# A change to a kernel

A Trainium2 kernel in raw Bass. Each change is traced through the code before it is run; then its result is given, and at the end why.

## The inputs

From the reference program:

~~~python
D_MODEL = 2048
BATCH = 1
SEQ = 256
DEPTH = 1
MEM_LEN = 256
EPS = 1e-6
D_FF = 5504
RW_HEADS = 16
RW_HEAD_DIM = 64
RW_WIDTH = RW_HEADS * RW_HEAD_DIM
RW_DECAY_LORA = 64
RW_ICLR_LORA = 64
RW_GATE_LORA = 160
RW_GN_EPS = 64e-5
RW_SPLITS = (RW_WIDTH, RW_WIDTH, RW_WIDTH, RW_DECAY_LORA, RW_ICLR_LORA, RW_GATE_LORA)
RW_COLS = 3 * RW_WIDTH + RW_DECAY_LORA + RW_ICLR_LORA + RW_GATE_LORA
NSA_HEADS = 16
NSA_KV_GROUPS = 4
NSA_HPG = NSA_HEADS // NSA_KV_GROUPS
NSA_HEAD_DIM = 64
NSA_WIDTH = NSA_HEADS * NSA_HEAD_DIM
NSA_KV_WIDTH = NSA_KV_GROUPS * NSA_HEAD_DIM
NSA_SPLITS = (NSA_WIDTH, NSA_KV_WIDTH, NSA_KV_WIDTH, NSA_KV_WIDTH, NSA_KV_WIDTH, NSA_KV_WIDTH, NSA_KV_WIDTH, 3 * NSA_HEADS)
NSA_COLS = NSA_WIDTH + 6 * NSA_KV_WIDTH + 3 * NSA_HEADS
CMP_BLOCK = 32
CMP_STRIDE = 16
CMP_HIDDEN = 128
SEL_BLOCK = 64
SEL_TOPK = 16
WINDOW = 512
Q_BLOCK = 128
FORCE_BONUS = 1000.0
ROPE_THETA = 500000.0
ROPE_DIM = NSA_HEAD_DIM // 4
MIX_WIDTH = RW_WIDTH + NSA_WIDTH
~~~

The reference program's inputs, by name, type and shape:

~~~text
x: float32 [1, 256, 2048]
mem: float32 [1, 256, 2048]
ffn1_pre_g: float32 [2048]
ffn1_w_gate: float32 [2048, 5504]
ffn1_w_up: float32 [2048, 5504]
ffn1_w_down: float32 [5504, 2048]
ffn1_post_g: float32 [2048]
mix_pre_g: float32 [2048]
w_in: float32 [2048, 5968]
rw_mu: float32 [3360]
rw_w0: float32 [1024]
rw_w_up: float32 [64, 1024]
rw_a0: float32 [1024]
rw_a_up: float32 [64, 1024]
rw_g_up: float32 [160, 1024]
rw_k_k: float32 [1024]
rw_k_a: float32 [1024]
rw_r_k: float32 [16, 64]
rw_ln_w: float32 [1024]
rw_ln_b: float32 [1024]
cmp_pe_k: float32 [32, 64]
cmp_w1_k: float32 [2048, 128]
cmp_w2_k: float32 [128, 64]
cmp_pe_v: float32 [32, 64]
cmp_w1_v: float32 [2048, 128]
cmp_w2_v: float32 [128, 64]
w_out: float32 [2048, 2048]
mix_post_g: float32 [2048]
mem_pre_g: float32 [2048]
mem_norm_g: float32 [2048]
mem_w_q: float32 [2048, 512]
mem_w_kv: float32 [2048, 1024]
mem_w_o: float32 [512, 2048]
mem_post_g: float32 [2048]
ffn2_pre_g: float32 [2048]
ffn2_w_gate: float32 [2048, 5504]
ffn2_w_up: float32 [2048, 5504]
ffn2_w_down: float32 [5504, 2048]
ffn2_post_g: float32 [2048]
~~~

## The kernel

This version passes the check below. Parts that the changes do not touch are left out, as marked.

~~~python
from contextlib import ExitStack
import numpy as np
import concourse.bass as bass
from concourse import mybir
F32 = mybir.dt.float32
F32R = mybir.dt.float32r
ALU = mybir.AluOpType
ACT = mybir.ActivationFunctionType
AX = mybir.AxisListType
P = 128
D = 2048
S = 256
TT = S // P
DK = D // P
FF = 5504
FK = FF // P
NCH = 512
# ... lines 18 to 22 left out
C = 64
# ... lines 24 to 26 left out
HD = 64
G = 4
# ... lines 29 to 33 left out
ROPE_H = 8
# ... lines 35 to 38 left out
RING = 4
SLAB = 2 * NCH
# ... lines 41 to 43 left out
PAIR = 2 * (DK // 2)
DOWN = (FK + 1) // 2
S_KV = 0
S_GU1 = S_KV + PAIR
S_DN1 = S_GU1 + FFN_PAIRS * PAIR
S_IN = S_DN1 + 4 * DOWN
S_OUT = S_IN + 6 * PAIR
S_MQ = S_OUT + 2 * PAIR
S_MO = S_MQ + PAIR // 2
S_GU2 = S_MO + 8
S_DN2 = S_GU2 + FFN_PAIRS * PAIR
# ... lines 55 to 57 left out
for _name, _n in (("mem", 16), ("ffn1", 16), ("mix", 16), ("mattn", 16), ("ffn2", 16), ("pe_k", 16), ("pe_v", 16),
# ... lines 59 to 61 left out
NCOLS = _at
# ... lines 63 to 108 left out
def mixing(nc, e):
    g_ = e
    (raw, ps, ident, cols, h) = (g_[n] for n in ("raw", "ps", "ident", "cols", "h"))
    (x_hi, x_lo, mc, rkv, yN, lora, nf, shb, dif, fst, w1, w2, vblk) = (g_[n] for n in (
        "x_hi", "x_lo", "mc", "rkv", "yN", "lora", "nf", "shb", "dif", "fst", "w1", "w2", "vblk"))
    (kdup, kc2, hid, hb, hidrep, qn, qr, kk2, vv, qnT, qrT, kT, p0, p1, pc, pcT, vbg, pT0, pT1, kcT, kcg, qrot, rt, gates,
     gg, sm, smc) = (g_[n] for n in (
         "kdup", "kc2", "hid", "hb", "hidrep", "qn", "qr", "kk2", "vv", "qnT", "qrT", "kT", "p0", "p1", "pc", "pcT", "vbg",
         "pT0", "pT1", "kcT", "kcg", "qrot", "rt", "gates", "gg", "sm", "smc"))
    (kkT, aT, wT, yR, wa_up, g_up, sq8, nrm, bZ, kZ, vZ, kkZ, Am, Zm, Ym, VtZ, KtZ, BtZ, Xm, Pd, iP, Bm, kp, tmp, rt_, Vt,
     Qb, Qk, Sc, SZ, Wc, Uc, UZ, Pe, vq, Sp, rtn, kkd, bon, Pn) = (g_[n] for n in (
# ... lines 120 to 126 stand in the diff
     y_hi_ready, y_lo_ready, Y_BASE, y_b) = (g_[n] for n in (
         "feat_rows", "feat_turned", "feat_T", "shifted", "mc_in", "w1_in", "loraw_in", "y_copied", "y_squared",
         "h_ready", "slab_used", "y_hi_ready", "y_lo_ready", "Y_BASE", "y_b"))
    V, A, T = nc.vector, nc.scalar, nc.tensor
    NS0 = S_IN + 3 * PAIR
    TL0 = S_IN + 5 * PAIR
    LEVELS = (2, 4, 8, 16, 32)
    DECAY = -float(np.exp(-0.5))
    cmp_add = msk("cmp_add").rearrange("p (t n) -> p t n", t=TT)
    cmp_mul = msk("cmp_mul").rearrange("p (t n) -> p t n", t=TT)
    cos = msk("cos").rearrange("p (t n) -> p t n", t=TT)
# ... lines 138 to 144 left out
    def pool_fn(pool):
# ... lines 146 to 148 left out
        for n, off in enumerate((OFF_KC, OFF_VC)):
            for tt in range(TT):
                src = nf[:, tt, off:off + G * HD].rearrange("p (g d) -> p g d", g=G).unsqueeze(2)
                v = G_.tensor_copy(kdup[:, n, tt], bc(src, [P, G, 2, HD]))
# ... lines 153 to 168 left out
    def turn(blocks):
        for m in range(blocks):
            w = P if m < 2 or blocks == 4 else 32
            for tt in range(TT):
                t = T.transpose(ps[0:w, 4 + m // 2, (m % 2) * S + tt * P:(m % 2) * S + (tt + 1) * P],
                                fst[:, tt, m * P:m * P + w], ident[:, :])
# ... lines 175 to 179 left out
    def in_pe(pe):
        with pe.Fori(0, 3) as i:
            for k in range(PAIR):
# ... lines 183 to 185 left out
                slab_products(pe, S_IN, i, PAIR, k, x_hi, x_lo, (2 * m, 2 * m + 1), NCH, 2 * (k // 8), m == 0, m == 7,
# ... lines 187 to 194 left out
        with pe.Fori(0, 2) as i:
# ... lines 196 to 199 left out
                slab_products(pe, NS0, i, PAIR, k, x_hi, x_lo, (2 * m, 2 * m + 1), NCH, 2 * (k // 8), m == 0, m == 7)
            pe.wait_ge(feat_rows, i * 2 + 7 + CREDIT)
        chunk_products(pe, TL0, None, 0, 0, NCH, 0)
        pe.wait_ge(feat_rows, 10 + CREDIT)
        chunk_products(pe, TL0, None, 0, 8, TAIL_IN, 2)
    def in_act(act):
        def rows(dst, bank0, w=NCH):
            for tt in range(TT):
                a = A.activation(dst(tt), ps[:, bank0 + tt, 0:w], ACT.Copy)
            a.then_inc(feat_rows, 1)
        def turned():
# ... lines 211 to 218 stand in the diff
                    act.wait_ge(feat_turned, i * 2 + CREDIT)
                    rows(lambda tt: fst[:, tt, :], 0)
            act.wait_ge(feat_turned, i * 2 + 1 + CREDIT)
            act.wait_ge(shifted, i * 2 + CREDIT)
            turned()
            used(act, S_IN, i, PAIR, PAIR - 1)
            rows(lambda tt: fst[:, tt, :], 2)
# ... lines 226 to 231 stand in the diff
                if k == 11:
                    used(act, NS0, i, PAIR, 7)
                    rows(lambda tt: nf[:, tt, bass.ds(i * (2 * NCH), NCH)], 0)
            used(act, NS0, i, PAIR, PAIR - 1)
            rows(lambda tt: nf[:, tt, bass.ds(i * (2 * NCH) + NCH, NCH)], 2)
        for k in range(PAIR):
            split_hi(act, TL0, None, 0, k, SLAB if k < 8 else 2 * TAIL_IN)
            if k == 11:
                used(act, TL0, None, 0, 7)
                rows(lambda tt: nf[:, tt, 4 * NCH:5 * NCH], 0)
        used(act, TL0, None, 0, PAIR - 1)
        for tt in range(TT):
# ... lines 244 to 250 left out
        A.activation(shb[0:32, 2, 1:S + 1], ps[0:32, 5, 0:S], ACT.Copy).then_inc(feat_T, 1)
    MU = COLS["mu"]
    def shift(dst, mu0, q, n):
        V.tensor_tensor(dif[0:q, 0:n, :], shb[0:q, 0:n, 0:S], shb[0:q, 0:n, 1:S + 1], ALU.subtract)
        settle()
        mu = cols[0:q, bass.ds(mu0, n)].unsqueeze(2)
        V.tensor_tensor(dif[0:q, 0:n, :], dif[0:q, 0:n, :], bc(mu, [q, n, S]), ALU.mult)
        settle()
        return V.tensor_tensor(dst, dif[0:q, 0:n, :], shb[0:q, 0:n, 1:S + 1], ALU.add)
    def in_dve(dve):
# ... lines 261 to 272 stand in the diff
        for k in range(PAIR):
            split_lo(dve, TL0, None, 0, k, SLAB if k < 8 else 2 * TAIL_IN)
    def in_last_shift(dve):
        dve.wait_ge(feat_T, 7 + CREDIT)
        shift(lora[:, 0:2, :], MU + 24, P, 2)
        settle()
        V.tensor_tensor(dif[0:32, 0, :], shb[0:32, 2, 0:S], shb[0:32, 2, 1:S + 1], ALU.subtract)
        settle()
        V.scalar_tensor_tensor(out=lora[0:32, 2, :], in0=dif[0:32, 0, :], scalar=cols[0:32, MU + 26:MU + 27],
                               in1=shb[0:32, 2, 1:S + 1], op0=ALU.mult, op1=ALU.add).then_inc(shifted, 1)
# ... lines 283 to 293 left out
    def pre_pe(pe):
        pe.wait_ge(sig("c_dup"), 1)
        for n in range(2):
            for g in range(G):
                for tt in range(TT):
                    t = T.transpose(ps[:, 6 * n + g // 2, (g % 2) * S + tt * P:(g % 2) * S + (tt + 1) * P],
                                    kdup[:, n, tt, g].rearrange("p a d -> p (a d)"), ident[:, :])
# ... lines 301 to 340 left out
    def pre_dve(dve):
# ... lines 342 to 344 left out
        V.tensor_copy(kc2[:, :, G, 0:32:2], cols[:, COLS["pe_k"]:COLS["pe_k"] + 32].rearrange("p (n j) -> p n j", n=2)
                      ).then_inc(sig("c_pe"), 1)
        in_last_shift(dve)
        for tt in range(TT):
            for kind in ("q", "k"):
                if kind == "q":
# ... lines 351 to 353 left out
                    cs, sn = (bc(a[:, tt].unsqueeze(1), [P, 16, ROPE_H]) for a in (cos, sin))
                    views = [(x1, x2, o1, o2, [rt[:, m, 0:16, :] for m in range(4)])]
                else:
# ... lines 357 to 361 left out
                    cs, sn = (bc(a[:, tt].unsqueeze(1), [P, 4, ROPE_H]) for a in (cos, sin))
                for x1, x2, o1, o2, tb in views:
                    settle()
                    V.tensor_tensor(tb[0], x1, cs, ALU.mult)
                    V.tensor_tensor(tb[1], x2, sn, ALU.mult)
                    V.tensor_tensor(tb[2], x2, cs, ALU.mult)
# ... lines 368 to 397 left out
    def nsa_pool(pool):
        def rows(n):
# ... lines 400 to 402 left out
            for b, off in enumerate((OFF_KS, OFF_KW)):
# ... lines 404 to 406 left out
        def values(n):
            for b, off in enumerate((OFF_VS, OFF_VW)):
# ... lines 409 to 423 left out
        with pool.Fori(1, G) as n:
# ... lines 425 to 430 left out
    def nsa_pe(pe):
        def turn_rows(n):
            pe.wait_ge(sig("g_rows"), n + 1)
            for src, b in ((qn, 0), (qr, 1)):
                for j in range(2):
                    for tt in range(TT):
                        T.transpose(ps[:, b, j * S + tt * P:j * S + (tt + 1) * P],
                                    src[:, tt, 2 * j:2 * j + 2, :].rearrange("p a d -> p (a d)"), ident[:, :])
            for b in range(2):
                for tt in range(TT):
                    t = T.transpose(ps[:, 2, b * S + tt * P:b * S + (tt + 1) * P],
                                    kk2[:, b, tt].rearrange("p a d -> p (a d)"), ident[:, :])
            t.then_inc(sig("g_turned"), 1)
        def scores(b):
            for p in range(2):
                r = slice(64 * p, 64 * p + 64)
# ... lines 447 to 455 left out
        def turn_probs(n, b):
            pe.wait_ge(sig("g_probs"), n * 2 + b + 1)
            if b == 0:
                pe.wait_ge(sig("g_o_out"), n + CREDIT)
                for tt in range(TT):
                    T.transpose(ps[:, 7, tt * P:(tt + 1) * P], pc[:, tt].rearrange("p a n -> p (a n)"), ident[:, :])
            for j in range(2):
                for p in range(2):
                    T.transpose(ps[:, 4 + j, p * S:p * S + P], p0[:, b, 2 * p + j, :], ident[:, :])
                    T.transpose(ps[:, 4 + j, p * S + P:(p + 1) * S], p1[:, b, 2 * p + j, 0:P], ident[:, :])
                    t = T.transpose(ps[:, 6, (2 * j + p) * P:(2 * j + p + 1) * P], p1[:, b, 2 * p + j, P:S], ident[:, :])
            t.then_inc(sig("g_p_turned"), 1)
        def outputs(n, b):
# ... lines 469 to 475 left out
            for j in range(2):
                for p in range(2):
                    r = slice(64 * p, 64 * p + 64)
# ... lines 479 to 504 left out
        with pe.Fori(0, G - 1) as n:
            group(n)
        group(G - 1, last=True)
    def nsa_act(act):
# ... lines 509 to 541 left out
        with act.Fori(0, G - 1) as n:
            group(n)
        group(G - 1, last=True)
    def nsa_dve(dve):
# ... lines 546 to 602 left out
        with dve.Fori(0, G - 1) as n:
            group(n)
        group(G - 1, last=True)
    def hsum(src, dst):
        for j in range(RW_T):
            m = T.matmul(dst, msk("hsel")[:, 16 * j:16 * j + 16], src[:, j, :], start=j == 0, stop=j == RW_T - 1)
        return m
    def hspread(src, bank0):
        for j in range(RW_T):
            m = T.matmul(ps[:, bank0 + j // 2, (j % 2) * S:(j % 2 + 1) * S], msk("hselT")[0:16, P * j:P * (j + 1)], src,
# ... lines 613 to 635 left out
    HALVES = (slice(0, C), slice(C, P))
# ... lines 637 to 643 left out
    def prepare(eng, n, keys_ready=None):
# ... lines 645 to 648 left out
        ka = bc(cols[:, bass.ds(n * 2 + COLS["k_a"], 2)].unsqueeze(2), [P, 2, S])
        rk = bc(cols[:, bass.ds(n * 2 + COLS["r_k"], 2)].unsqueeze(2), [P, 2, S])
# ... lines 651 to 686 left out
        for p, rr in enumerate(HALVES):
            cs = slice(p * C, (p + 1) * C)
# ... lines 689 to 691 left out
            eng.tensor_tensor(bZ[rr, :, cs], blk4(tmp[rr]), blk4(iP[rr]), ALU.mult)
            x = eng.tensor_tensor(kZ[rr, :, cs], blk4(kp[rr]), blk4(iP[rr]), ALU.mult)
# ... lines 694 to 699 left out
    def rec_pool(pool):
        with pool.Fori(1, RW_T // 2) as n:
# ... lines 702 to 705 left out
    def rec_pe(pe):
        with pe.Fori(0, RW_T // 2) as i:
# ... lines 708 to 725 left out
            def turn(src, n):
# ... lines 727 to 731 left out
                for u in range(8):
                    t = T.transpose(ps[:, 4 + u // 4, (u % 4) * P:(u % 4 + 1) * P], src[:, u, :], ident[:, :])
# ... lines 734 to 736 left out
            for n in range(len(LEVELS)):
                for g in range(2):
# ... lines 739 to 743 left out
                    for u in range(4 * g, 4 * g + 4):
                        m = T.transpose(ps[:, 6 + g, (u % 4) * P:(u % 4 + 1) * P], Xm[:, u, :], ident[:, :])
# ... lines 746 to 756 left out
            for c in range(NC):
                for j in range(2):
                    u, js = j * NC + c, slice(j * C, (j + 1) * C)
# ... lines 760 to 766 left out
                if c < NC - 1:
                    for j in range(2):
                        u, js = j * NC + c, slice(j * C, (j + 1) * C)
# ... lines 770 to 810 left out
    def rec_act(act):
        with act.Fori(0, RW_T // 2) as i:
# ... lines 813 to 816 left out
            for p, r in enumerate(HALVES):
# ... lines 818 to 821 left out
            for n in range(len(LEVELS)):
# ... lines 823 to 825 left out
                if 1 <= n <= 3:
                    act.wait_ge(sig("r_turned"), i * 3 + n)
                    if n == 1:
                        for p, r in enumerate(HALVES):
                            A.activation(Vt[r, :, :], banks(4, 2, P)[r, :, p * C:(p + 1) * C], ACT.Copy)
                    A.activation((VtZ, KtZ, BtZ)[n - 1][:, :, :], banks(4, 2, P), ACT.Copy).then_inc(sig("r_t"), 1)
            for c in range(NC):
                act.wait_ge(sig("r_Uc"), i * NC + c + 1)
                act.wait_ge(sig("r_y"), i * NC + c + CREDIT)
                for p, r in enumerate(HALVES):
# ... lines 836 to 847 left out
    def rec_dve(dve):
        masks2 = [bc(msk(f"up{b}").unsqueeze(1), [P, 4, C]) for b in LEVELS]
        eye = bc(ident[:, :].unsqueeze(1), [P, 4, P])
        def step(i, last=False):
# ... lines 852 to 887 left out
            for c in range(NC):
# ... lines 889 to 894 left out
                if c < NC - 1:
# ... lines 896 to 906 left out
                    for p, rr in enumerate(HALVES):
                        x = V.tensor_copy(SZ[rr, :, p * C:(p + 1) * C], Sc[rr, :, :])
                    x.then_inc(sig("r_SZ"), 1)
        with dve.Fori(0, RW_T // 2 - 1) as i:
# ... lines 911 to 930 left out
        for n, src in enumerate((yR, yN)):
            dve.wait_ge(y_hi_ready, n + 1)
            ks = slice(n * RW_T, (n + 1) * RW_T)
            V.tensor_tensor(x_lo[:, ks, :], src[:, :, :], x_hi[:, ks, :].bitcast(F32), ALU.subtract).then_inc(y_lo_ready, 1)
    def out_pe(pe):
        b = Y_BASE["mix"]
        pe.wait_ge(y_lo_ready, 2)
        with pe.Fori(0, 2) as i:
# ... lines 939 to 942 left out
    def out_act(act):
        root_tables()
        with act.Fori(0, 2) as i:
            for k in range(PAIR):
                split_hi(act, S_OUT, i, PAIR, k, SLAB)
                if k == 13:
                    square_y(act, y_b, Y_BASE["mix"], i, 0)
            square_y(act, y_b, Y_BASE["mix"], i, 1)
    def out_dve(dve):
        with dve.Fori(0, 2) as i:
            for k in range(PAIR):
                split_lo(dve, S_OUT, i, PAIR, k, SLAB)
# ... lines 955 to 978 left out
        nsa_dve(dve)
        kk_dve(dve)
        rec_dve(dve)
        out_dve(dve)
    return {"pe": pe_fn, "act": act_fn, "dve": dve_fn, "pool": pool_fn}
def memory_attention(nc, e):
    (ps, ident, qs, mqT, mp, mpT, memKT, memV, stat, x_hi, x_lo, y_b) = (e[n] for n in (
        "ps", "ident", "qs", "mqT", "mp", "mpT", "memKT", "memV", "stat", "x_hi", "x_lo", "y_b"))
    (sig, split_hi, split_lo, slab_products, chunk_products, used, square_y, copy_y, y_copied, y_squared, Y_BASE) = (
        e[n] for n in ("sig", "split_hi", "split_lo", "slab_products", "chunk_products", "used", "square_y", "copy_y",
# ... lines 989 to 994 stand in the diff
        chunk_products(pe, S_MQ, None, 0, 0, NCH, 0, fresh=3)
        pe.wait_ge(sig("mq_rows"), 1)
        for a in range(MH):
            for tt in range(TT):
                t = T.transpose(ps[:, 2 + a // 2, (a % 2) * S + tt * P:(a % 2) * S + (tt + 1) * P],
                                qs[:, tt, a * P:(a + 1) * P], ident[:, :])
        t.then_inc(sig("mq_turned"), 1)
        pe.wait_ge(sig("mq_T"), 1)
        for tt in range(TT):
            for a in range(MH):
# ... lines 1005 to 1008 left out
        for a in range(MH):
            for kb in range(2):
                for tt in range(TT):
                    t = T.transpose(ps[:, a, kb * S + tt * P:kb * S + (tt + 1) * P], mp[:, tt, a, kb * P:(kb + 1) * P],
                                    ident[:, :])
        t.then_inc(sig("m_turned"), 1)
        pe.wait_ge(sig("m_pT"), 1)
        for a in range(MH):
            for kb in range(2):
                m = T.matmul(ps[:, 4 + a // 2, (a % 2) * S:(a % 2 + 1) * S], memV[:, kb, a * P:(a + 1) * P],
                             mpT[:, a, kb, :], start=kb == 0, stop=kb == 1)
        m.then_inc(sig("m_o"), 1)
        pe.wait_ge(sig("m_o_lo"), 1)
        b = Y_BASE["mem"]
        for c in range(4):
            if c >= 2:
                pe.wait_ge(y_copied, b + c - 1 + CREDIT)
# ... lines 1026 to 1032 stand in the diff
            a = A.activation(qs[:, tt, :], ps[:, tt, :], ACT.Copy)
        a.then_inc(sig("mq_rows"), 1)
        act.wait_ge(sig("mq_turned"), 1)
        A.activation(mqT[:, :, :], banks(2, 2, S), ACT.Copy).then_inc(sig("mq_T"), 1)
        act.wait_ge(sig("m_max"), 1)
        for tt in range(TT):
            for n in range(MH):
                c = 34 + 4 * tt + n
                a = A.activation(mp[:, tt, n, :], ps[:, 4 + 2 * tt + n // 2, (n % 2) * S:(n % 2 + 1) * S], ACT.Exp,
                                 scale=SCALE, bias=stat[:, c:c + 1], accum_out=stat[:, c + 8:c + 9])
        a.then_inc(sig("m_exp"), 1)
        act.wait_ge(sig("m_turned"), 1)
        A.activation(mpT[:, :, :, :].rearrange("p a k t -> p (a k) t"), banks(0, 4, S), ACT.Copy).then_inc(sig("m_pT"), 1)
        act.wait_ge(sig("m_o"), 1)
        A.activation(x_hi[:, 0:MH, :], banks(4, 2, S), ACT.Copy).then_inc(sig("m_o_hi"), 1)
        e["root_tables"]()
        for k in range(8):
            split_hi(act, S_MO, None, 0, k, SLAB)
# ... lines 1051 to 1057 stand in the diff
        V.drain()
        V.tensor_scalar(stat[:, 34:42], stat[:, 50:58], -SCALE, None, ALU.mult).then_inc(sig("m_max"), 1)
        dve.wait_ge(sig("m_exp"), 1)
        V.reciprocal(stat[:, 50:58], stat[:, 42:50])
        V.drain()
        v = mp[:, :, :, :].rearrange("p t a n -> p (t a) n")
        V.tensor_tensor(v, v, bc(stat[:, 50:58].unsqueeze(2), [P, 8, S]), ALU.mult).then_inc(sig("m_probs"), 1)
        dve.wait_ge(sig("m_o_hi"), 1)
        V.tensor_tensor(x_lo[:, 0:MH, :], banks(4, 2, S), x_hi[:, 0:MH, :].bitcast(F32),
                        ALU.subtract).then_inc(sig("m_o_lo"), 1)
        for k in range(8):
            split_lo(dve, S_MO, None, 0, k, SLAB)
# ... lines 1070 to 1080 left out
def build(nc, A, out):
    with ExitStack() as ctx:
# ... lines 1083 to 1095 left out
        raw = keep("raw", [P, RING, SLAB])
        w_hi = keep("w_hi", [P, RING, SLAB], F32R)
        w_lo = keep("w_lo", [P, RING, SLAB], F32R)
        h = keep("h", [P, TT, D])
        memKT = keep("memKT", [P, MH, S])
        memV = keep("memV", [P, TT, MEM_W])
        ident = keep("ident", [P, P])
        cols = keep("cols", [P, NCOLS])
# ... lines 1104 to 1107 left out
        BIG = o
# ... lines 1109 to 1112 left out
        gain = at("gain", [P, D], BIG + 88064)
        y_x = at("y_x", [P, TT, D], XT)
        y_b = at("y_b", [P, TT, D], BIG)
        y_last = at("y_last", [P, TT, NCH], BIG + 96256)
        xn = at("xn", [P, TT, D], BIG + 46592)
        mem_sb = at("mem_sb", [P, TT, D], BIG + 62976)
        k_rows = at("k_rows", [P, TT, MEM_W], BIG)
        W0 = 4 * RING * SLAB
# ... lines 1121 to 1163 left out
        aT = at("aT", [P, RW_T, S], 8 * RING * SLAB)
        wT = at("wT", [P, RW_T, S], 8 * RING * SLAB + 8192)
# ... lines 1166 to 1210 left out
        slab_in = [sem(f"slab_in{n}") for n in range(RING)]
# ... lines 1212 to 1214 left out
        x_in, mem_in = sem("x_in"), [sem(f"mem_in{k}") for k in range(4)]
        ident_in, cols_in = sem("ident_in"), sem("cols_in")
        mc_in, w1_in, loraw_in, gain_in = sem("mc_in"), sem("w1_in"), sem("loraw_in"), sem("gain_in")
        out_done = sem("out_done")
# ... lines 1219 to 1222 left out
        x_turned = sem("x_turned")
# ... lines 1224 to 1232 left out
        h_ready = sem("h_ready")
# ... lines 1234 to 1243 left out
        def col(name, n=0, w=1):
            return cols[:, COLS[name] + n:COLS[name] + n + w]
# ... lines 1246 to 1248 left out
        def load_slab(sp, s0, reg, step, k, src, width):
            s = s0 + k
            shift = 0 if reg is None else reg * step
            if reg is not None or s >= RING:
                sp.wait_ge(lo_ready, shift + (s - RING + 1))
            sp.dma_start(raw[:, s % RING, 0:width], src).then_inc(slab_in[s % RING], 16)
        def split_hi(act, s0, reg, step, k, width):
            s = s0 + k
            act.wait_ge(slab_in[s % RING],
                        16 * (s // RING + 1) + (0 if reg is None else reg * (16 * step // RING)))
            if reg is not None or s >= RING:
                act.wait_ge(slab_used, (0 if reg is None else reg * step) + (s - RING + 1))
            nc.scalar.activation(w_hi[:, s % RING, 0:width], raw[:, s % RING, 0:width], ACT.Copy).then_inc(hi_ready, 1)
        def split_lo(dve, s0, reg, step, k, width):
            s = s0 + k
            dve.wait_ge(hi_ready, (0 if reg is None else reg * step) + s + 1)
            nc.vector.tensor_tensor(w_lo[:, s % RING, 0:width], raw[:, s % RING, 0:width],
                                    w_hi[:, s % RING, 0:width].bitcast(F32), ALU.subtract).then_inc(lo_ready, 1)
        def slab_products(pe, s0, reg, step, k, hi, lo, kts, width, bank, first, last, fresh=None):
# ... lines 1268 to 1271 left out
            for n, kt in enumerate(kts):
                wh = w_hi[:, s % RING, n * width:(n + 1) * width]
                wl = w_lo[:, s % RING, n * width:(n + 1) * width]
                for tt in range(TT):
                    acc = ps[:, bank + tt, 0:width]
                    xh = hi[:, kt, tt * P:(tt + 1) * P]
                    begin, finish = first and n == 0, last and n == len(kts) - 1
                    nc.tensor.matmul(acc, xh, wh, start=begin, stop=False)
                    nc.tensor.matmul(acc, xh, wl, start=False, stop=False)
                    mm = nc.tensor.matmul(acc, lo[:, kt, tt * P:(tt + 1) * P], wh, start=False, stop=finish)
            mm.then_inc(slab_used, 1)
        def used(eng, s0, reg, step, k):
            eng.wait_ge(slab_used, (0 if reg is None else reg * step) + s0 + k + 1)
        def chunk_products(pe, s0, reg, step, k0, width, bank, fresh=None):
            for m in range(DK // 2):
                slab_products(pe, s0, reg, step, k0 + m, x_hi, x_lo, (2 * m, 2 * m + 1), width, bank,
# ... lines 1288 to 1294 stand in the diff
                nc.scalar.activation(xn[:, tt, cs], src[:, tt, cs], ACT.Square,
# ... lines 1296 to 1308 stand in the diff
            nc.vector.tensor_scalar(stat[:, 4:6], stat[:, 10:12], 1.0 / D, EPS, ALU.mult, ALU.add).then_inc(ms_ready, 1)
            dve.wait_ge(root_ready, n + 1)
            nc.vector.reciprocal(stat[:, 6:8], stat[:, 8:10])
            nc.vector.drain()
            for q in range(4):
                for tt in range(TT):
# ... lines 1315 to 1321 stand in the diff
                                               scalar=col(gname, kt), in1=x_hi[:, kt, :].bitcast(F32),
                                               op0=ALU.mult, op1=ALU.subtract).then_inc(x_lo_ready, 1)
        def norm_pe(pe, n):
            for b in range(DK // 2):
                if b >= 6:
                    pe.wait_ge(x_lo_ready, DK * n + 2 * (b - 5))
                for m in range(2):
                    for tt in range(TT):
                        pe.wait_ge(xn_ready, 8 * n + 2 * (b // 2) + tt + 1)
                        t = nc.tensor.transpose(ps[:, N_BANKS[b % 6], m * S + tt * P:m * S + (tt + 1) * P],
                                                xn[:, tt, (2 * b + m) * P:(2 * b + m + 1) * P], ident[:, :])
                t.then_inc(x_turned, 1)
# ... lines 1334 to 1346 left out
        def scale_y(pool, m, y):
            pool.wait_ge(gain_in, 16 * (m + 1))
            for k in range(3):
                pool.wait_ge(y_squared, 4 * m + k + 1)
                for tt in range(TT):
                    c = slice(k * NCH, (k + 1) * NCH)
                    x = nc.gpsimd.tensor_tensor(y[:, tt, c], y[:, tt, c], gain[:, c], ALU.mult)
                x.then_inc(y_scaled, 1)
        def post_norm_dve(dve, m, y, half):
# ... lines 1356 to 1361 left out
            nc.vector.tensor_scalar(stat[:, 26:28], stat[:, 24:26], 1.0 / D, EPS, ALU.mult, ALU.add).then_inc(y_ms, 1)
# ... lines 1363 to 1368 left out
            for tt in range(TT):
                r = stat[:, 32 + tt:33 + tt]
                for src, c in ((y[:, tt, 0:2 * NCH], slice(0, 2 * NCH)), (y[:, tt, 2 * NCH:3 * NCH], slice(2 * NCH, 3 * NCH)),
                               (y_last[:, tt, :], slice(3 * NCH, 4 * NCH))):
                    v = nc.vector.scalar_tensor_tensor(out=h[:, tt, c], in0=src, scalar=r, in1=h[:, tt, c],
                                                       op0=ALU.mult, op1=ALU.add)
                    if c.start != 2 * NCH:
                        v.then_inc(h_ready, 1)
            nc.vector.drain()
        def root_tables():
            nc.scalar.activation(stat[:, 60:61], cols[:, 0:1], ACT.Square)
# ... lines 1380 to 1384 left out
        def from_residual(act, m):
            return lambda k: act.wait_ge(h_ready, 4 * m + k + 1)
# ... lines 1387 to 1399 left out
                pe.wait_ge(prod_ready, n + b)
            for k in range(PAIR // 2):
                slab_products(pe, s0, reg, PAIR, 8 + k, x_hi, x_lo, (2 * k, 2 * k + 1), width, 2, k == 0, k == 7)
        def turn_prod(pe, f, n, blocks):
            b = FFN_PAIRS * f
            pe.wait_ge(prod_ready, n + b)
            pe.wait_ge(hT_lo_ready, n + (b - 1) + CREDIT)
            for tt in range(TT):
                for m in range(blocks):
                    t = nc.tensor.transpose(ps[:, 4 + tt, m * P:(m + 1) * P], prod[:, tt, m * P:(m + 1) * P], ident[:, :])
# ... lines 1410 to 1416 stand in the diff
                if k == 11:
                    gate_act(act, f, s0, i, reg, width)
        def hT_hi_evict(act, f, n, blocks):
            act.wait_ge(prod_turned, n + FFN_PAIRS * f + CREDIT)
            for tt in range(TT):
                a = nc.scalar.activation(hT_hi[:, bass.ds((n - 1) * 4, blocks), tt * P:(tt + 1) * P],
                                         ps[:, 4 + tt, 0:blocks * P].rearrange("p (m t) -> p m t", t=P), ACT.Copy)
            a.then_inc(hT_hi_ready, 1)
        def gate_act(act, f, s0, i, reg, width):
            n = reg if reg is not None else i
            used(act, s0, reg, PAIR, 7)
            if reg is not None or i > 0:
                act.wait_ge(prod_ready, n + FFN_PAIRS * f)
            for tt in range(TT):
                a = nc.scalar.activation(sg[:, tt, 0:width], ps[:, tt, 0:width], ACT.Silu)
# ... lines 1432 to 1438 stand in the diff
                if k == 8 and (reg is not None or i > 0):
                    hT_lo_evict(dve, f, n, NCH // P)
        def make_prod(dve, f, s0, n, reg, last_slab, width):
            b = FFN_PAIRS * f
            dve.wait_ge(gate_ready, n + b)
            used(dve, s0, reg, PAIR, last_slab)
            dve.wait_ge(prod_turned, n + (b - 1) + CREDIT)
            for tt in range(TT):
                v = nc.vector.tensor_tensor(prod[:, tt, 0:width], ps[:, 2 + tt, 0:width], sg[:, tt, 0:width], ALU.mult)
            v.then_inc(prod_ready, 1)
        def hT_lo_evict(dve, f, n, blocks):
            dve.wait_ge(hT_hi_ready, n + FFN_PAIRS * f)
            for tt in range(TT):
                kt = bass.ds((n - 1) * 4, blocks)
                v = nc.vector.tensor_tensor(hT_lo[:, kt, tt * P:(tt + 1) * P],
                                            ps[:, 4 + tt, 0:blocks * P].rearrange("p (m t) -> p m t", t=P),
                                            hT_hi[:, kt, tt * P:(tt + 1) * P].bitcast(F32), ALU.subtract)
# ... lines 1456 to 1461 left out
        def ffn_sp(sp, s0, gu, gu_t, dn):
            for k in range(PAIR):
                load_slab(sp, s0, None, 0, k, gu[0, k], SLAB)
            with sp.Fori(1, LASTP) as i:
                for k in range(PAIR):
                    load_slab(sp, s0, i, PAIR, k, gu[bass.ds(i, 1), k].rearrange("a p w -> (a p) w"), SLAB)
            for k in range(PAIR):
                load_slab(sp, pair_base(s0, LASTP), None, 0, k, gu_t[k], 2 * TAIL_F)
            s1 = pair_base(s0, FFN_PAIRS)
            with sp.Fori(0, 2) as i:
                for k in range(2 * DOWN):
                    w = down_width(k)
                    load_slab(sp, s1, i, 2 * DOWN, k, dn[bass.ds(i, 1), k].rearrange("a p w -> (a p) w")[:, 0:w], w)
        def ffn_pe(pe, f, s0):
            ffn_pair_pe(pe, f, s0, 0, None, NCH)
            with pe.Fori(1, LASTP) as i:
# ... lines 1478 to 1483 left out
            with pe.Fori(0, 2) as i:
# ... lines 1485 to 1492 left out
        def ffn_act(act, f, s0):
            ffn_pair_act(act, f, s0, 0, None, NCH)
            with act.Fori(1, LASTP) as i:
# ... lines 1496 to 1499 left out
            root_tables()
            with act.Fori(0, 2) as i:
                for k in range(2 * DOWN):
                    split_hi(act, s1, i, 2 * DOWN, k, down_width(k))
# ... lines 1504 to 1506 left out
        def ffn_dve(dve, f, s0):
            ffn_pair_dve(dve, f, s0, 0, None, NCH)
            with dve.Fori(1, LASTP) as i:
# ... lines 1510 to 1514 left out
            with dve.Fori(0, 2) as i:
                for k in range(2 * DOWN):
                    split_lo(dve, s1, i, 2 * DOWN, k, down_width(k))
                    if k == DOWN + 3:
                        used(dve, s1, i, 2 * DOWN, DOWN - 1)
                        copy_y(dve, y_x, i, 0)
                used(dve, s1, i, 2 * DOWN, 2 * DOWN - 1)
                copy_y(dve, y_x, i, 1)
            nc.vector.drain()
        Y_BASE = {0: 0, "mix": 4, "mem": 8, 1: 12}
        drams_of = A.get
        env = dict(locals())
        mix = mixing(nc, env)
        mat = memory_attention(nc, env)
        block = ctx.enter_context(nc.Block())
# ... lines 1530 to 1540 stand in the diff
            with sp.Fori(0, 5) as i:
                for k in range(PAIR):
                    load_slab(sp, S_IN, i, PAIR, k, drams["w_in"][bass.ds(i, 1), k].rearrange("a p w -> (a p) w"), SLAB)
            for k in range(PAIR // 2):
                load_slab(sp, S_IN + 5 * PAIR, None, 0, k, drams["w_in5"][k], SLAB)
            for k in range(PAIR // 2):
                load_slab(sp, S_IN + 5 * PAIR, None, 0, 8 + k, drams["w_in_t"][k], 2 * TAIL_IN)
            with sp.Fori(0, 2) as i:
                for k in range(PAIR):
                    load_slab(sp, S_OUT, i, PAIR, k, drams["w_out"][bass.ds(i, 1), k].rearrange("a p w -> (a p) w"), SLAB)
            for k in range(8):
                load_slab(sp, S_MQ, None, 0, k, drams["w_mq"][k], SLAB)
# ... lines 1553 to 1564 stand in the diff
            pool.dma_start(gain[:, :], drams["post1"].partition_broadcast(P)).then_inc(gain_in, 16)
            scale_y(pool, 0, y_x)
            pool.wait_ge(slab_used, S_IN)
            pool.wait_ge(h_ready, 4)
            pool.dma_start(mc[:, :], drams["mc"]).then_inc(mc_in, 16)
            pool.dma_start(w1[:, 0], drams["w1_k"]).then_inc(w1_in, 16)
            pool.dma_start(w1[:, 1], drams["w1_v"]).then_inc(w1_in, 16)
            pool.dma_start(w2[:, 0, :], drams["w2_k"]).then_inc(w1_in, 16)
            pool.dma_start(w2[:, 1, :], drams["w2_k"]).then_inc(w1_in, 16)
            pool.dma_start(w2[:, 2, :], drams["w2_v"]).then_inc(w1_in, 16)
            mix["pool"](pool)
            pool.dma_start(gain[:, :], drams["post2"].partition_broadcast(P)).then_inc(gain_in, 16)
            scale_y(pool, 1, y_b)
            pool.wait_ge(h_ready, 2 * 4)
            pool.dma_start(gain[:, :], drams["post3"].partition_broadcast(P)).then_inc(gain_in, 16)
            scale_y(pool, 2, y_b)
            pool.wait_ge(hT_hi_ready, 2 * FFN_PAIRS)
            pool.wait_ge(hT_lo_ready, 2 * FFN_PAIRS + CREDIT)
            pool.dma_start(gain[:, :], drams["post4"].partition_broadcast(P)).then_inc(gain_in, 16)
            scale_y(pool, 3, y_x)
        @block.scalar
        def _(act):
            for name in ("feat_rows", "feat_T"):
                act.sem_inc(env[name], CREDIT)
            for name in ("g_o_out", "r_y_out"):
# ... lines 1590 to 1598 stand in the diff
                        a = nc.scalar.activation(k_rows[:, tt, :], ps[:, tt, :], ACT.Copy)
                    a.then_inc(kv_rows, 1)
            used(act, S_KV, None, 0, PAIR - 1)
            for tt in range(TT):
                a = nc.scalar.activation(memV[:, tt, :], ps[:, 2 + tt, :], ACT.Copy)
            a.then_inc(kv_rows, 1)
            act.wait_ge(k_turned, 1)
# ... lines 1606 to 1622 stand in the diff
        def _(dve):
# ... lines 1624 to 1643 stand in the diff
        def _(pe):
            for name in ("prod_turned", "feat_turned"):
                pe.sem_inc(env[name], CREDIT)
            for name in ("g_o", "r_y"):
                pe.sem_inc(sig(name), CREDIT)
            pe.wait_ge(ident_in, 16)
            norm_pe(pe, 0)
            for c in range(2):
                chunk_products(pe, S_KV, None, 0, 8 * c, NCH, 2 * c, fresh=0 if c == 0 else None)
            pe.wait_ge(kv_rows, 1)
            for hh in range(MH):
                for tt in range(TT):
                    t = nc.tensor.transpose(ps[:, 4 + hh // 2, (hh % 2) * S + tt * P:(hh % 2) * S + (tt + 1) * P],
                                            k_rows[:, tt, hh * P:(hh + 1) * P], ident[:, :])
# ... lines 1658 to 1661 left out
            ffn_pe(pe, 0, S_GU1)
            norm_pe(pe, 2)
            mix["pe"](pe)
# ... lines 1665 to 1667 left out
            ffn_pe(pe, 1, S_GU2)
# ... lines 1669 to 1676 left out
def down_slabs(w):
    out = np.zeros((4, DOWN, P, SLAB), w.dtype)
    for c in range(4):
        x = w[:, c * NCH:(c + 1) * NCH].reshape(FK, P, NCH)
        out[c, :DOWN - 1] = x[:FK - 1].reshape(DOWN - 1, 2, P, NCH).transpose(0, 2, 1, 3).reshape(DOWN - 1, P, SLAB)
        out[c, DOWN - 1, :, :NCH] = x[FK - 1]
    return out.reshape(2, 2 * DOWN, P, SLAB)
# ... lines 1684 to 1688 left out
def channel_columns(parts):
    done = []
    for v, n in parts:
# ... lines 1692 to 1694 left out
        done.append(x.reshape(n, P).T)
    return np.concatenate(done, axis=1)
def kernel(**inputs):
# ... lines 1698 to 1700 left out
    t = {"x": z["x"], "mem": z["mem"]}
# ... lines 1702 to 1716 left out
    t["cols"] = channel_columns([
# ... lines 1718 to 1720 left out
    t["ident"] = np.eye(P, dtype=np.float32)
# ... lines 1722 to 1727 left out
    for n, a in enumerate(("ffn1_post_g", "mix_post_g", "mem_post_g", "ffn2_post_g")):
        t[f"post{n + 1}"] = z[a]
    nc = bacc.Bacc("TRN2", target_bir_lowering=False, num_devices=1)
    arrays, drams = {}, {}
    for name, a in t.items():
        a = np.ascontiguousarray(a)
        arrays[f"in_{name}_dram"] = a
        drams[name] = nc.dram_tensor(f"in_{name}_dram", a.shape, mybir.dt.from_np(a.dtype), kind="ExternalInput").ap()
    out = nc.dram_tensor("out_0_dram", (1, S, D), F32, kind="ExternalOutput").ap()
    build(nc, drams, out)
    r = run_bass_kernel_spmd(nc, [arrays], core_ids=[0])
    return r.results[0]["out_0_dram"]
~~~

## The check

Each version is built for the chip and then run in the instruction-level simulator with its race detector on. The run must end, and the outputs must be finite and agree with the reference within bounds. A version can fail by a data race, a semaphore race, a deadlock, NaN or inf, wrong values, a read of memory that it has not written, or a refusal by the build. The simulator fills memory that was never written with NaN and refuses most reads of bytes that still belong to an earlier tile. The race detector takes semaphore waits and drains, with what follows from them, as order. Queue order serves between TensorE's matmuls and transposes, except in the row-tile case below; on another engine it does not order a compute instruction's write after an earlier compute instruction's read, whatever the distance. It also counts as data races, when nothing orders them, two engines on one PSUM bank and 32-partition quadrant, reads included; two matmuls from different row tiles of one tiling mode into one bank and quadrant; and two Pool instructions in which different Q7 cores both read or both write the same 16 partitions, the cores being counted from each operand's start partition. A wait on an engine's compute instruction covers its earlier compute instructions. Most reads of SBUF or PSUM bytes last written under another tensor's name are refused, padding included.

## Change 1, to the kernel above

~~~diff
--- before.py
+++ after.py
@@ -120,7 +120,7 @@
          "kkT", "aT", "wT", "yR", "wa_up", "g_up", "sq8", "nrm", "bZ", "kZ", "vZ", "kkZ", "Am", "Zm", "Ym", "VtZ", "KtZ",
          "BtZ", "Xm", "Pd", "iP", "Bm", "kp", "tmp", "rt_", "Vt", "Qb", "Qk", "Sc", "SZ", "Wc", "Uc", "UZ", "Pe",
          "vq", "Sp", "rtn", "kkd", "bon", "Pn"))
-    root_tables = g_["root_tables"]
+    root_tables, AHEAD = g_["root_tables"], g_["AHEAD"]
     (sig, col, msk, split_hi, split_lo, slab_products, chunk_products, used, square_y, copy_y) = (g_[n] for n in (
         "sig", "col", "msk", "split_hi", "split_lo", "slab_products", "chunk_products", "used", "square_y", "copy_y"))
     (feat_rows, feat_turned, feat_T, shifted, mc_in, w1_in, loraw_in, y_copied, y_squared, h_ready, slab_used,
@@ -211,8 +211,8 @@
             for b in range(2):
                 a = A.activation(shb[:, 2 * b:2 * b + 2, 1:S + 1], bank(4 + b, S), ACT.Copy)
             a.then_inc(feat_T, 1)
-        with act.Fori(0, 3) as i:
-            for k in range(PAIR):
+        def streams(i, done=0):
+            for k in range(done, PAIR):
                 split_hi(act, S_IN, i, PAIR, k, SLAB)
                 if k == 11:
                     used(act, S_IN, i, PAIR, 7)
@@ -226,6 +226,9 @@
             act.wait_ge(feat_turned, i * 2 + 2 + CREDIT)
             act.wait_ge(shifted, i * 2 + 1 + CREDIT)
             turned()
+        streams(0, AHEAD)
+        with act.Fori(1, 3) as i:
+            streams(i)
         with act.Fori(0, 2) as i:
             for k in range(PAIR):
                 split_hi(act, NS0, i, PAIR, k, SLAB)
@@ -261,12 +264,15 @@
         dve.wait_ge(mc_in, 16)
         V.memset(shb[:, :, 0:1], 0.0)
         settle()
-        with dve.Fori(0, 3) as i:
-            for k in range(PAIR):
+        def streams(i, done=0):
+            for k in range(done, PAIR):
                 split_lo(dve, S_IN, i, PAIR, k, SLAB)
             for c in range(2):
                 dve.wait_ge(feat_T, i * 2 + c + 1 + CREDIT)
                 shift(rkv[:, bass.ds(i * 8 + 4 * c, 4), :], i * 8 + (MU + 4 * c), P, 4).then_inc(shifted, 1)
+        streams(0, AHEAD)
+        with dve.Fori(1, 3) as i:
+            streams(i)
         with dve.Fori(0, 2) as i:
             for k in range(PAIR):
                 split_lo(dve, NS0, i, PAIR, k, SLAB)
@@ -989,6 +995,7 @@
                        "y_copied", "y_squared", "Y_BASE"))
     V, A, T = nc.vector, nc.scalar, nc.tensor
     SCALE = float(MEM_W // MH) ** -0.5
+    AHEAD = e["AHEAD"]
     def banks(n, m, w):
         return ps[:, n:n + m, :].rearrange("p a (b w) -> p (a b) w", w=w)
     def pe_fn(pe):
@@ -1026,7 +1033,7 @@
             for m in range(2):
                 slab_products(pe, S_MO, None, 0, 2 * c + m, x_hi, x_lo, (2 * m, 2 * m + 1), NCH, 2 * (c % 2), m == 0, m == 1)
     def act_fn(act):
-        for k in range(8):
+        for k in range(AHEAD, 8):
             split_hi(act, S_MQ, None, 0, k, SLAB)
         used(act, S_MQ, None, 0, 7)
         for tt in range(TT):
@@ -1051,7 +1058,7 @@
         for c in range(4):
             square_y(act, y_b, Y_BASE["mem"], None, c)
     def dve_fn(dve):
-        for k in range(8):
+        for k in range(AHEAD, 8):
             split_lo(dve, S_MQ, None, 0, k, SLAB)
         dve.wait_ge(sig("m_scores"), 1)
         V.tensor_reduce(stat[:, 50:58], banks(4, 4, S), AX.X, ALU.max)
@@ -1288,7 +1295,8 @@
                               m == 0, m == DK // 2 - 1, fresh)
         HALF = [(tt, f) for tt in range(TT) for f in range(2)]
         N_BANKS = (4, 5, 6, 7, 2, 3)
-        def norm_act(act, n, src, gname, half_ready):
+        AHEAD = RING
+        def norm_sums_act(act, n, src, half_ready):
             for k, (tt, f) in enumerate(HALF):
                 half_ready(k)
                 cs = slice(f * (D // 2), (f + 1) * (D // 2))
@@ -1296,13 +1304,16 @@
                                      accum_out=stat[:, k:k + 1]).then_inc(sq_ready, 1)
             act.wait_ge(ms_ready, n + 1)
             nc.scalar.activation(stat[:, 8:10], stat[:, 4:6], ACT.Sqrt).then_inc(root_ready, 1)
+        def norm_turn_act(act, n, gname, s0, done=0):
             for b in range(DK // 2):
+                if b in (3, 4, 5, 6) and b - 3 >= done:
+                    split_hi(act, s0, None, 0, b - 3, SLAB)
                 act.wait_ge(x_turned, 8 * n + b + 1)
                 for m in range(2):
                     kt = 2 * b + m
                     nc.scalar.activation(x_hi[:, kt, :], ps[:, N_BANKS[b % 6], m * S:(m + 1) * S], ACT.Copy,
                                          scale=col(gname, kt)).then_inc(x_hi_ready, 1)
-        def norm_dve(dve, n, src, gname):
+        def norm_rows_dve(dve, n, src):
             dve.wait_ge(sq_ready, 4 * (n + 1))
             nc.vector.tensor_reduce(stat[:, 10:12], stat[:, 0:4].rearrange("p (t f) -> p t f", f=2), AX.X, ALU.add)
             nc.vector.drain()
@@ -1315,7 +1326,10 @@
                     cs = slice(q * (D // 4), (q + 1) * (D // 4))
                     nc.vector.tensor_scalar(xn[:, tt, cs], src[:, tt, cs], stat[:, 6 + tt:7 + tt], None,
                                             ALU.mult).then_inc(xn_ready, 1)
+        def norm_turn_dve(dve, n, gname, s0):
             for kt in range(DK):
+                if kt >= 2 and kt % 4 == 2:
+                    split_lo(dve, s0, None, 0, kt // 4, SLAB)
                 dve.wait_ge(x_hi_ready, DK * n + 2 * (kt // 2) + 2)
                 b = N_BANKS[kt // 2 % 6]
                 nc.vector.scalar_tensor_tensor(out=x_lo[:, kt, :], in0=ps[:, b, (kt % 2) * S:(kt % 2 + 1) * S],
@@ -1410,7 +1424,7 @@
             t.then_inc(prod_turned, 1)
         def ffn_pair_act(act, f, s0, i, reg, width):
             n = reg if reg is not None else i
-            for k in range(PAIR):
+            for k in range(AHEAD if i == 0 else 0, PAIR):
                 split_hi(act, s0, reg, PAIR, k, 2 * width)
                 if k == 8 and (reg is not None or i > 0):
                     hT_hi_evict(act, f, n, NCH // P)
@@ -1432,7 +1446,7 @@
             a.then_inc(gate_ready, 1)
         def ffn_pair_dve(dve, f, s0, i, reg, width):
             n = reg if reg is not None else i
-            for k in range(PAIR):
+            for k in range(AHEAD if i == 0 else 0, PAIR):
                 split_lo(dve, s0, reg, PAIR, k, 2 * width)
                 if k == 3 and (reg is not None or i > 0):
                     make_prod(dve, f, s0, n, reg, -1, NCH)
@@ -1530,11 +1544,11 @@
         drams = A
         @block.sync
         def _(sp):
+            sp.dma_start(cols[:, :], drams["cols"]).then_inc(cols_in, 16)
+            sp.dma_start(ident[:, :], drams["ident"]).then_inc(ident_in, 16)
             for k, (tt, f) in enumerate(HALF):
                 cs = slice(f * (D // 2), (f + 1) * (D // 2))
                 sp.dma_start(mem_sb[:, tt, cs], drams["mem"][0, tt * P:(tt + 1) * P, cs]).then_inc(mem_in[k], 16)
-            sp.dma_start(ident[:, :], drams["ident"]).then_inc(ident_in, 16)
-            sp.dma_start(cols[:, :], drams["cols"]).then_inc(cols_in, 16)
             for k in range(PAIR):
                 load_slab(sp, S_KV, None, 0, k, drams["w_kv"][k], SLAB)
             ffn_sp(sp, S_GU1, drams["gu1"], drams["gu1_t"], drams["dn1"])
@@ -1553,12 +1567,14 @@
             for k in range(8):
                 load_slab(sp, S_MO, None, 0, k, drams["w_mo"][k], SLAB)
             ffn_sp(sp, S_GU2, drams["gu2"], drams["gu2_t"], drams["dn2"])
-            for tt in range(TT):
-                sp.wait_ge(h_ready, 4 * 3 + 2 * (tt + 1))
-                sp.dma_start(out[0, tt * P:(tt + 1) * P, :], h[:, tt, :]).then_inc(out_done, 16)
-            sp.wait_ge(out_done, 16 * TT)
+            for k, (tt, f) in enumerate(HALF):
+                cs = slice(f * (D // 2), (f + 1) * (D // 2))
+                sp.wait_ge(h_ready, 4 * 3 + k + 1)
+                sp.dma_start(out[0, tt * P:(tt + 1) * P, cs], h[:, tt, cs]).then_inc(out_done, 16)
+            sp.wait_ge(out_done, 16 * len(HALF))
         @block.gpsimd
         def _(pool):
+            pool.wait_ge(mem_in[3], 16)
             pool.dma_start(h[:, :, :], drams["x"].rearrange("a (t p) d -> p (a t) d", p=P)).then_inc(x_in, 16)
             pool.wait_ge(hT_hi_ready, FFN_PAIRS)
             pool.wait_ge(hT_lo_ready, FFN_PAIRS + CREDIT)
@@ -1590,9 +1606,14 @@
                 act.sem_inc(sig(name), CREDIT)
             act.wait_ge(cols_in, 16)
             root_tables()
-            norm_act(act, 0, mem_sb, "mem", lambda k: act.wait_ge(mem_in[k], 16))
-            for k in range(PAIR):
+            norm_sums_act(act, 0, mem_sb, lambda k: act.wait_ge(mem_in[k], 16))
+            norm_turn_act(act, 0, "mem", S_KV)
+            for k in range(AHEAD, PAIR):
                 split_hi(act, S_KV, None, 0, k, SLAB)
+                if k == 9:
+                    act.wait_ge(x_in, 16)
+                    act.wait_ge(x_turned, 8)
+                    norm_sums_act(act, 1, h, lambda k: None)
                 if k == 11:
                     used(act, S_KV, None, 0, 7)
                     for tt in range(TT):
@@ -1606,17 +1627,25 @@
             for b in range(2):
                 a = nc.scalar.activation(memKT[:, 2 * b:2 * b + 2, :], ps[:, 4 + b, :].rearrange("p (m t) -> p m t", t=S), ACT.Copy)
             a.then_inc(mem_kv_ready, 1)
-            act.wait_ge(x_in, 16)
-            norm_act(act, 1, h, "ffn1", lambda k: None)
+            norm_turn_act(act, 1, "ffn1", S_GU1)
             ffn_act(act, 0, S_GU1)
             post_norm_act(act, 0)
-            norm_act(act, 2, h, "mix", from_residual(act, 0))
+            for k in range(2):
+                split_hi(act, S_IN, None, 0, k, SLAB)
+            norm_sums_act(act, 2, h, from_residual(act, 0))
+            norm_turn_act(act, 2, "mix", S_IN, done=2)
             mix["act"](act)
             post_norm_act(act, 1)
-            norm_act(act, 3, h, "mattn", from_residual(act, 1))
+            for k in range(2):
+                split_hi(act, S_MQ, None, 0, k, SLAB)
+            norm_sums_act(act, 3, h, from_residual(act, 1))
+            norm_turn_act(act, 3, "mattn", S_MQ, done=2)
             mat["act"](act)
             post_norm_act(act, 2)
-            norm_act(act, 4, h, "ffn2", from_residual(act, 2))
+            for k in range(2):
+                split_hi(act, S_GU2, None, 0, k, SLAB)
+            norm_sums_act(act, 4, h, from_residual(act, 2))
+            norm_turn_act(act, 4, "ffn2", S_GU2, done=2)
             ffn_act(act, 1, S_GU2)
             post_norm_act(act, 3)
         @block.vector
@@ -1624,20 +1653,26 @@
             for name in ("hT_lo_ready", "y_copied", "shifted"):
                 dve.sem_inc(env[name], CREDIT)
             dve.wait_ge(cols_in, 16)
-            norm_dve(dve, 0, mem_sb, "mem")
-            for k in range(PAIR):
+            norm_rows_dve(dve, 0, mem_sb)
+            norm_turn_dve(dve, 0, "mem", S_KV)
+            for k in range(AHEAD, PAIR):
                 split_lo(dve, S_KV, None, 0, k, SLAB)
-            dve.wait_ge(x_in, 16)
-            norm_dve(dve, 1, h, "ffn1")
+                if k == 11:
+                    dve.wait_ge(x_in, 16)
+                    norm_rows_dve(dve, 1, h)
+            norm_turn_dve(dve, 1, "ffn1", S_GU1)
             ffn_dve(dve, 0, S_GU1)
             post_norm_dve(dve, 0, y_x, 0.5)
-            norm_dve(dve, 2, h, "mix")
+            norm_rows_dve(dve, 2, h)
+            norm_turn_dve(dve, 2, "mix", S_IN)
             mix["dve"](dve)
             post_norm_dve(dve, 1, y_b, 1.0)
-            norm_dve(dve, 3, h, "mattn")
+            norm_rows_dve(dve, 3, h)
+            norm_turn_dve(dve, 3, "mattn", S_MQ)
             mat["dve"](dve)
             post_norm_dve(dve, 2, y_b, 1.0)
-            norm_dve(dve, 4, h, "ffn2")
+            norm_rows_dve(dve, 4, h)
+            norm_turn_dve(dve, 4, "ffn2", S_GU2)
             ffn_dve(dve, 1, S_GU2)
             post_norm_dve(dve, 3, y_x, 0.5)
         @block.tensor
~~~

### Trace

1. Hunks in the diff's order.
   - `mixing`: `AHEAD` is fetched from the environment.
   - `in_act` and `in_dve`: the first of three `Fori(0, 3)` trips is peeled as `streams(0, AHEAD)`, then `Fori(1, 3)`. Touches `slab_in`, `slab_used`, `hi_ready`, `lo_ready`, `feat_rows`, `feat_turned`, `feat_T`, `shifted`.
   - `memory_attention`: the S_MQ splits start at `AHEAD`.
   - `norm_act` becomes `norm_sums_act` and `norm_turn_act`, the latter with up to four `split_hi` inside at b = 3..6.
   - `norm_dve` becomes `norm_rows_dve` and `norm_turn_dve`, the latter with four `split_lo` at kt = 2, 6, 10, 14.
   - FFN pair loops: pair 0 starts at `AHEAD`.
   - SP: `cols` and `ident` load first, and the output goes in four half-row DMAs on `h_ready`. Pool: the x load waits for `mem_in[3]`.
   - ACT and DVE main bodies: norm 1's sums and rows move inside the S_KV split loops, at k == 9 on ACT and k == 11 on DVE. Two splits go ahead of norms 2, 3 and 4.

2. Slab numbering. `AHEAD = RING` is 4, `PAIR` is 16, `S_KV` is 0 and `S_GU1` is 16. Each split adds one, so slab s gives `hi_ready` = s + 1 after ScalarE and `lo_ready` = s + 1 after VectorE. Norm 0's turn covers slabs 0..3 and the loop `range(AHEAD, PAIR)` covers 4..15, so none is repeated or skipped. For norms 2 to 4, `range(2)` covers 0 and 1, and `done=2` leaves b = 5, 6 for slabs 2 and 3. That also makes four.

3. Do the splits inside norm 0's turn form a cycle? DVE at kt = 2 waits `hi_ready` 1, issued by ACT at b = 3 after evicting b = 0..2, which needs `x_turned` 3. PE holds back on `x_lo_ready` only from b = 6: `x_lo_ready >= 2*(b - 5)`, that is 2 at b = 6 and 4 at b = 7. DVE makes kt = 0, 1 before its first split, so b = 6 is served. At kt = 6 it waits for slab 1 (ACT b = 4), at kt = 10 for slab 2 (b = 5), at kt = 14 for slab 3 (b = 6, after evicting b = 5, `x_turned` 6). PE's b = 7 needs kt 2 and 3, both after slab 0's split and before slab 1's. Every wait has a producer ahead of it, so norm 0 completes.

4. Are `xn` and `stat` safe under the earlier norm 1 sums? ACT evicts b = 7 of norm 0 only after `x_turned` 8, and the loop repeats `act.wait_ge(x_turned, 8)`. So the transposes that read `xn` are done before the Squares overwrite it. `stat[:, 0:4]` was read by norm 0's reduce before `ms_ready` 1, on which ACT has waited. No data race arises here.

5. The S_KV loop on ACT. First trip k = 4: `split_hi` waits `slab_in[0] >= 32` and `slab_used >= 1`, which PE delivers once slab 0's products are done. Trips 5..8 are the same with `slab_used` 2..5. At k = 9 it waits `slab_used >= 6`, then increments `hi_ready` to 10. The new block follows in the same trip: wait `x_in`, wait `x_turned`, then `norm_sums_act(act, 1, h, lambda k: None)`.

6. What does that call wait for? It issues four Squares, taking `sq_ready` from 4 to 8. Then it runs `act.wait_ge(ms_ready, n + 1)` with n = 1, so `ms_ready >= 2`, before the Sqrt. ACT's stream reaches `split_hi` for k = 10 only after this wait passes.

7. Who raises `ms_ready` to 2? The printed increment is the `tensor_scalar(stat[:, 4:6], ...)` in `norm_rows_dve`, once per norm. Norm 0 gives 1, so the second must come from `norm_rows_dve(dve, 1, h)`. On DVE this call stands under `if k == 11`, after that trip's `split_lo`. None of the printed `sem_inc(..., CREDIT)` lists names `ms_ready`; `y_ms` is another semaphore.

8. Can DVE reach k == 11? Its trip k = 9 waits `hi_ready >= 10`, met by step 5. Trip k = 10 runs `split_lo(dve, S_KV, None, 0, 10, SLAB)`, whose first instruction is `dve.wait_ge(hi_ready, ... + s + 1)` with s = 10, so `hi_ready >= 11`. The eleventh increment is ACT's `split_hi` of slab 10, which stands behind the `ms_ready >= 2` wait. DVE therefore stops at k = 10, and k = 11 would need 12 as well.

9. Can anything else break the loop? PE needs `lo_ready` for slab 10 and stops after slab 9. SP loads run ahead on `lo_ready` and never touch `hi_ready`. Pool waits for `hT_hi_ready`, far later. The visible `hi_ready` increment is in `split_hi` on ACT alone. The Trainium skill describes the ScalarE and VectorE queues as strict FIFO, so neither engine can step past its blocked wait. ACT holds at `ms_ready` 1 and DVE holds at `hi_ready` 10, each needing the other.

10. Remaining places, briefly. The peeled `streams(0, AHEAD)` passes the integer 0 as `reg`, so the waits reduce to constants and equal the old first trip. The output DMA for half k waits `h_ready >= 12 + k + 1`. `post_norm_dve` increments after the columns 0:1024 update, and after the columns 1536:2048 one, so the count tracks `HALF` order.

11. PSUM banks 4 and 5 in norm 1. The old `xn_ready` order followed the memKT copies; now PE's norm 1 transposes would depend on a wait in left-out lines 1658 to 1661. That cannot be settled from the printed lines, and it lies after the point where execution stops.

12. Weighing. The cycle in steps 6 to 8 involves only fixed program order and counts, so it holds on every schedule, and it is met in the S_KV stage before any later doubt. Nothing earlier appears faulty. The forecast is that the run stops with ACT waiting for `ms_ready` 2 and DVE waiting for `hi_ready` 11: a deadlock.

Verdict before the run: it deadlocks (chance of passing: 3 in 100).

### Result

The version deadlocked.

~~~text
DeadlockException: Deadlock detected!
simulate(): machine quiescent with 43 timeline(s) still parked — deadlock:
  core 0 I-1666: parked on SemWait { wait: SyncWait { sync_type: semaphore, id: 132, ant_name: Some("hT_hi_ready"), wait_mode: sem_ge_imm, wait_value: Some(11), wait_reg: None }, receive_overhead_ns: 8 }
  core 0 I-187: parked on SemWait { wait: SyncWait { sync_type: semaphore, id: 105, ant_name: Some("lo_ready"), wait_mode: sem_ge_imm, wait_value: Some(11), wait_reg: None }, receive_overhead_ns: 0 }
  core 0 I-2038: parked on SemWait { wait: SyncWait { sync_type: semaphore, id: 120, ant_name: Some("ms_ready"), wait_mode: sem_ge_imm, wait_value: Some(2), wait_reg: None }, receive_overhead_ns: 8 }
  core 0 I-4272: parked on SemWait { wait: SyncWait { sync_type: semaphore, id: 104, ant_name: Some("hi_ready"), wait_mode: sem_ge_imm, wait_value: Some(11), wait_reg: None }, receive_overhead_ns: 7 }
  core 0 I-6516: parked on SemWait { wait: SyncWait { sync_type: semaphore, id: 105, ant_name: Some("lo_ready"), wait_mode: sem_ge_imm, wait_value: Some(11), wait_reg: None }, receive_overhead_ns: 29 }
[cut]
~~~

## Trying a fix

Steps 6 to 8 found it: I-2038 on ms_ready 2 is ACT inside trip k = 9, and I-4272 on hi_ready 11 is DVE's split_lo of slab 10, ahead of its k == 11 block. DVE must run norm_rows_dve no later than k = 9.

~~~diff
--- before.py
+++ after.py
@@ -1658,5 +1658,5 @@
             for k in range(AHEAD, PAIR):
                 split_lo(dve, S_KV, None, 0, k, SLAB)
-                if k == 11:
+                if k == 9:
                     dve.wait_ge(x_in, 16)
                     norm_rows_dve(dve, 1, h)
~~~

DVE's trip k = 9 needs hi_ready 10, which ACT gives before its sums. DVE then meets sq_ready 8, raises ms_ready to 2, and ACT's Sqrt answers with root_ready 2, so both go on to slab 10. The hidden risk is step 11: norm 1's transposes write banks 2 to 5, and their order after the memV and memKT copies rests on left-out lines, likely a wait on mem_kv_ready. Chance of passing: 77 in 100.

The patched version passed the check.

The run confirms that the cycle is gone; the patched version was not run on a chip. The patch cures the fault and keeps the early norm 1, giving up only DVE's splits of slabs 10 and 11 ahead of its rows. The cause's "must run norm_rows_dve no later than k = 9" holds while ACT's block stays there; by the counts ACT's block at k == 11 would also do. The forecast's `mem_kv_ready` wait guesses at left-out lines.

## Why change 1 failed

The rule comes from the code's wait counts together with in-order queues, which the Trainium skill states for ScalarE and VectorE as strict FIFO: an engine has to issue what the other waits for before it waits itself for something that the other issues only after that wait. Before the change both engines ran norm 1 after their whole S_KV loops, so no S_KV split stood behind its handshake. A chip would hang on the same waits (not run).

The trace in hindsight. The forecast was right. Steps 6 to 8 decided it, and the message bears them out. Step 9's stalled PE fits one of the waits on `lo_ready` 11; the other fits SP's load of slab 14, a stall that the step does not name.

Step 9's "PE needs `lo_ready` for slab 10 and stops after slab 9" rests on the left-out opening lines of `slab_products`, so it is likely rather than shown by the printed code.

Step 11 left open the order of norm 1's transposes on banks 4 and 5, resting on left-out lines; the deadlock does not settle it. The patched version keeps that code and was not refused for it.

To carry over. When a block with a handshake between two in-order engines is moved into paired loops that also hand each other slabs, check that each engine reaches its half before a trip that needs the other engine's later increment.
